# A change to a kernel

A Trainium2 kernel in raw Bass. Each change is traced through the code before it is run; then its result is given, and at the end why.

## The inputs

From the reference program:

~~~python
D_MODEL = 2048
BATCH = 1
SEQ = 256
DEPTH = 1
ATT_HEADS = 16
ATT_KV_HEADS = 2
HEAD_DIM = 64
ATT_WIDTH = ATT_HEADS * HEAD_DIM
KV_WIDTH = ATT_KV_HEADS * HEAD_DIM
GROUP = ATT_HEADS // ATT_KV_HEADS
WINDOW = 128
BLOCK = 128
ROT_DIM = HEAD_DIM // 4
ROPE_THETA = 500000.0
HG_HEADS = 8
HG_EXPAND = 128
HG_HEAD_V = 128
HG_F_WIDTH = HG_HEADS * HG_EXPAND
HG_V_WIDTH = HG_HEADS * HG_HEAD_V
CHUNK = 64
N_LB = DEPTH + 1
FFN_HIDDEN = ((8 * D_MODEL // 3 + 255) // 256) * 256
N_MOD = 6
IN_COLS = ATT_WIDTH + 2 * KV_WIDTH + 2 * HG_F_WIDTH + 2 * HG_V_WIDTH + 2 * D_MODEL
EPS = 1e-6
MIX_WIDTH = D_MODEL
HEAD_DIM_2 = 128
ATTN_WIDTH = MIX_WIDTH // 2
ATTN_HEADS = ATTN_WIDTH // HEAD_DIM_2
POOL_WIDTH = MIX_WIDTH - ATTN_WIDTH
POOL_WINDOWS = (2, 4, 8, 16)
POOL_GROUPS = len(POOL_WINDOWS)
POOL_GROUP_WIDTH = POOL_WIDTH // POOL_GROUPS
IN_WIDTH = 3 * ATTN_WIDTH + POOL_WIDTH
MOBA_BLOCK = 256
MOBA_TOPK = 3
Q_CHUNK = 64
REL_BUCKETS = 32
REL_MAX_DIST = 1024
NEG = -1e30
def setup_inputs(seed=0):
    out = dict(first_inputs(seed))
    for name, value in second_inputs(seed + 1).items():
        if name != "x":
            out[name + "_2"] = value
    return out
def setup_inputs(seed=0):
    import zlib
    import numpy as np
    out = dict(_drawn_inputs(seed))
    spreads = {}
    factors = {'attn_sinks': 2.972,
     'hg_lower_bounds': 3.87,
     'hg_norm': 3.149,
     'attn_norm_g_2': 5.415,
     'q_norm_g_2': 8.0,
     'k_norm_g_2': 8.0,
     'ffn_norm_g_2': 4.986,
     'conv_b_2': 8.0}
    for name, (base, spread) in spreads.items():
        noise = np.random.default_rng([zlib.crc32(name.encode()), seed]).standard_normal(out[name].shape)
        drawn = base * np.exp(spread * noise) if base else spread * noise
        out[name] = __import__('jax').numpy.asarray(drawn.astype(out[name].dtype))
    for name, factor in factors.items():
        out[name] = (out[name] * factor).astype(out[name].dtype)
    return out
~~~

## The kernel

This version passes the check below. Parts that the changes do not touch are left out, as marked.

~~~python
import math
import numpy as np
import concourse.bass as bass
from concourse import mybir
from contextlib import ExitStack
F32 = mybir.dt.float32
R32 = mybir.dt.float32r
BF16 = mybir.dt.bfloat16
I32 = mybir.dt.int32
ALU = mybir.AluOpType
ACT = mybir.ActivationFunctionType
AX = mybir.AxisListType
ds = bass.ds
P = 128
S = 256
D = 2048
DT = D // P
# ... lines 18 to 20 left out
HGH = 8
# ... lines 22 to 39 left out
PAR = {}
_n = 0
for _name, _w in (("c", DT), ("b_ada", 6 * DT), ("g_pre_mix", DT), ("g_post_mix", DT), ("g_pre_ffn", DT),
                  ("g_post_ffn", DT), ("sinks", HEADS1), ("lb0", HGH), ("lb1", HGH), ("hg_norm", 1),
# ... lines 44 to 48 left out
CON = {}
# ... lines 50 to 106 left out
class Job:
    def __init__(self, name, iters, groups, ada=(), korder=None, by_k=False, slow=0):
        self.korder, self.slow = korder, slow
        self.name, self.iters, self.groups, self.ada = name, iters, groups, list(ada)
# ... lines 111 to 115 left out
        self.ends = {p: g for p, (g, c) in enumerate(self.where) if c == self.chunks[g] - 1}
        self.done = {g: p + 1 for p, g in self.ends.items()}
        assert iters == 1 or (self.n % RING == 0 and len(groups) % 2 == 0)
def two_block_kernel(nc, xT, params, cons, level_in, count_in, hot_in, rel_bias, pos, w_ada, w_in, w_attn, w_hgrn, w_out,
                     w_ffn_in, w_ffn_out, w_in2, pool_w, w_out2, w_up, w_down, out, stop_after=None):
    ctx = ExitStack()
    with ctx:
# ... lines 123 to 154 left out
        X = place("X", [P, DT, 2 * S], R32)
        cursor[0] += 32
        mx, mx1, negm, den, es = [place(n, [P, 2, 4]) for n in ("mx", "mx1", "negm", "den", "es")]
        lbc = place("lbc", [P, 6, HGH])
        REG = (cursor[0] + 63) // 64 * 64 + 96
# ... lines 160 to 166 left out
        proj = place("proj", [P, NP1, S], at=REG)
        QA, KA, VA, QH, FH, IH, GH = 0, 8, 9, 10, 18, 26, 34
        HQ, HF, HI, HG = 10, 11, 12, 13
        heads4 = proj[:, HQ:NP1, :].rearrange("p (h f) s -> p h f s", f=4)
# ... lines 171 to 266 left out
        S1 = {n: sem("a1_" + n) for n in ("trig", "tab", "swap", "kr", "dup", "dupo", "vt", "vo", "qswap", "qr",
                                          "s", "mx", "e", "es", "pn", "pt", "pto", "pv", "hi", "lo", "kv_now", "step")}
        SH = {n: sem("hg_" + n) for n in ("act", "prep", "ln", "cp", "d", "exp", "pr", "ma", "o", "oo", "sq", "ss", "rs", "full", "hi", "lo", "lbm", "lbe", "s", "vx", "m", "mo", "lr", "g1", "g2", "k", "cum", "pq", "rk", "nm")}
        S2 = {n: sem("a2_" + n) for n in ("sq", "ss", "rs", "qk", "vt", "vo", "row", "rowo", "dr", "hk", "s", "mx", "e",
                                          "pn", "pt", "pto", "pv", "ao", "hi", "lo", "mix", "mixp", "step", "unit", "pw", "pwm", "pfu", "phi", "plo")}
# ... lines 272 to 283 left out
        jobs = [
# ... lines 285 to 288 left out
            Job("gh", 4, [wide(w_in, 0, DT, GATE_H, 2 * CW), wide(w_in, 0, DT, GATE_H + CW, 2 * CW)]),
# ... lines 290 to 309 left out
        for n, j in enumerate(jobs):
# ... lines 311 to 313 left out
            r += j.iters * j.n
            h += j.iters * j.n
            G += j.iters * len(j.groups)
            j.a0 = a
            j.blocks = len(j.ada) // DT
            m += j.iters * j.blocks + j.slow
            a += j.iters * len(j.ada)
        J = {j.name: j for j in jobs}
        gate_landed = [0] * GATE_RING
        for j in jobs:
            if j.ada:
                j.ring = len(GATES[j.name][1])
                j.gate_before = list(gate_landed)
                for n in range(j.ring):
                    gate_landed[n] += j.iters * len(j.ada) // j.ring
# ... lines 329 to 343 left out
        def landing_of(j, i, q):
# ... lines 345 to 350 left out
            return landing(j.prev, j.prev.iters - 1, j.prev.n - RING + q)
# ... lines 352 to 368 left out
        def head_turns(name, i):
            return (4, 6, 7) if name == "m1" and not is_first(i) else (2, 4, 5)
        def sum_at(j, b):
            return 13 if b < j.blocks - 1 else None
        def all_sums(j):
            return sums_done(j, j.iters - 1, len(j.groups) - 1)
# ... lines 375 to 381 left out
        def is_static(v):
            return isinstance(v, int)
        def is_first(v):
            return is_static(v) and v == 0
        def turns(eng, n, body):
            body(0)
            if n == 2:
                body(1)
            elif n > 2:
                with eng.Fori(1, n) as i:
                    body(i)
        def all_turns(eng, j, body, peel=False):
            if peel and j.iters > 2:
                body(j, 0, False)
                with eng.Fori(1, j.iters - 1) as i:
                    body(j, i, False)
            elif j.iters == 2:
                body(j, 0, False)
            elif j.iters > 2:
                with eng.Fori(0, j.iters - 1) as i:
                    body(j, i, False)
            body(j, j.iters - 1, True)
# ... lines 404 to 431 left out
        def P_(name, a=0, b=None):
            lo, hi = PAR[name]
            return par[:, lo + a:(hi if b is None else lo + b)]
        def C_(name, a=0, b=None):
            lo, hi = CON[name]
            return con[:, lo + a:(hi if b is None else lo + b)]
        @block.sync
        def _(sp):
# ... lines 440 to 443 left out
            def load(j, i, k, src):
                s = slot_of(j, k)
                sp.wait_ge(raw_used, landing(j, i, k) - RING + 1)
                if not is_static(i):
# ... lines 448 to 460 left out
            def load_slow(j, i, kk):
                n, slots = SLOW[j.name][0], slow_w[j.name]
                k, s = DT * n + 4 * i + kk, kk % len(slots)
                if is_first(i) and kk == 0:
                    sp.wait_ge(ada_mm, j.m0 + j.iters * j.blocks)
                    sp.wait_ge(gate_used, J["hg"].a0 + J["hg"].iters * len(J["hg"].ada))
                if kk >= len(slots) or not is_first(i):
                    sp.wait_ge(slow_used, k - len(slots) + 1)
                if not is_static(i):
                    sp.sem_inc(sp_parted, 1)
                c0 = (j.m0 + j.iters * j.blocks) * GATE_CB
                sp.dma_start(slots[s][:, :], ada_v[:, ds(4 * i + kk, 1), c0:c0 + GATE_CB].rearrange("p k n -> p (k n)")
                             ).then_inc(slow_in[j.name][s], 16)
            def load_gate(j, i, k):
# ... lines 475 to 483 left out
                if not is_static(i):
# ... lines 485 to 487 left out
            def job_turn(j, i, final):
                if is_first(i) and j.name == "out":
                    sp.wait_ge(SH["lo"], HGH)
# ... lines 491 to 516 left out
        def _(pool):
# ... lines 518 to 520 left out
            if runs("out"):
                pool.wait_ge(pe_chunk, chunks_done(J["wh"], J["wh"].iters - 1, 1))
# ... lines 523 to 546 left out
        def _(act):
# ... lines 548 to 569 left out
            def job(j, after=None, side=None, funcs=None, peel=False):
                if funcs:
                    act.preload_act_table(funcs)
                def turn(j, i, final):
                    for p in range(j.n):
                        nxt = ahead(j, i, p, final)
                        if nxt and not split_late(j, p, final):
                            high(j, i, p)
                        if side:
                            side(i, p, final)
                        if p in j.ends and j.next is None and final and p == j.n - 1:
                            for t in range(2):
                                act.wait_ge(pe_chunk, chunks_done(j, i, j.ends[p]) + t)
                                nc.scalar.activation(half[:, bank_of(j, j.ends[p]) // 2, t, :],
                                                     psg[:, bank_of(j, j.ends[p]) + t, CW:2 * CW], ACT.Copy
                                                     ).then_inc(half_ready, 1)
                        elif p in j.ends:
                            g = j.ends[p]
                            take_half(j, i, g)
                            if after:
                                after(i, g)
                all_turns(act, j, turn, peel)
# ... lines 592 to 618 left out
            def pair_squares(j, sqb, summed):
                def side(i, p, final):
                    if p == 1 and not is_first(i):
                        summed(i - 1, 3)
                        pair_square(sqb, y, 8 * i - 2)
                    if p - 2 in j.ends and p != 1:
                        g = j.ends[p - 2]
                        summed(i, g)
                        pair_square(sqb, y, 8 * i + 2 * g)
# ... lines 628 to 646 left out
            def first_operand(q):
                act.wait_ge(mod_ready, q + 1)
                for t in range(4 * q, 4 * q + 4):
                    ins = nc.scalar.activation(X[:, t, 0:S], x1[:, t, :], ACT.Identity, scale=coef[:, 0, t:t + 1],
# ... lines 651 to 667 left out
                def side(i, p, final):
                    if p == 0:
                        load(3)
                    if p < 15 and p % 5 == 0:
                        rows_out(2 * (p // 5) + 2)
                    if p < 15 and p % 5 == 4:
                        rows_out(2 * (p // 5) + 3)
                    if p == 19:
                        rows_out(8)
                    if p == 18:
                        act.wait_ge(S1["vt"], 1)
                        for b in range(4):
                            g = pss[:, 3, 0:S].rearrange("p (a g d) -> p g a d", a=2, g=2)[:, b // 2]
                            ins = nc.scalar.activation(v4[:, b, :, :], g, ACT.Copy)
                        ins.then_inc(S1["vo"], 1)
# ... lines 683 to 690 left out
            def head_inputs(h):
                nc.scalar.activation(hg_l[:, :], one(proj[:, ds(4 * h + HF, 1), :]), ACT.Ln, bias=eps_col[:, 1:2]
                                     ).then_inc(SH["ln"], 1)
                nc.scalar.activation(hg_q[:, :], one(proj[:, ds(4 * h + HQ, 1), :]), ACT.Copy)
                nc.scalar.activation(hg_v[:, :], one(proj[:, ds(4 * h + HI, 1), :]), ACT.Copy).then_inc(SH["cp"], 1)
            def head_decay(h):
                act.wait_ge(SH["d"], h + 1)
                nc.scalar.activation(decay[:, :, :], decay[:, :, :], ACT.Exp).then_inc(SH["exp"], 1)
            def head_rstd(h):
                act.wait_ge(SH["ss"], h + 1)
                nc.scalar.activation(o_rs[:, :], pss[:, 3, 0:S], ACT.Ln, scale=1.0 / P, bias=eps_col[:, 0:1]
                                     ).then_inc(SH["lr"], 1)
                act.wait_ge(SH["lr"], h + 1)
                nc.scalar.activation(o_rs[:, :], o_rs[:, :], ACT.Exp, scale=-0.5).then_inc(SH["rs"], 1)
            def head_high(h):
# ... lines 706 to 712 stand in the diff
                    act.wait_ge(SH["s"], h + 1)
                    nc.scalar.activation(v_rows[:, :, :].rearrange("p a s -> p (a s)"), pss[:, 2, 0:S], ACT.Copy)
                    nc.scalar.activation(s_all[0:CH, 1:6:4, :], pss[0:CH, 2, S:S + P].rearrange("p (a s) -> p a s", a=2), ACT.Copy)
                    nc.scalar.activation(s_all[:, 2:4, :].rearrange("p a s -> p (a s)"), pss[:, 2, S + P:2 * S], ACT.Copy
                                         ).then_inc(SH["vx"], 1)
                    if not ends:
                        apart()
                        head_inputs(h + 1)
                if p == 2 and not begins:
                    head_high(h - 1)
                if p == 3:
# ... lines 724 to 730 stand in the diff
                if p == turns_[1] and not ends:
                    head_decay(h + 1)
            def sigmoid(t, n):
                nc.scalar.activation(t, t, ACT.Exp, scale=-1.0).then_inc(SH["g1"], 1)
                act.wait_ge(SH["g1"], n + 1)
                apart()
                nc.scalar.activation(t, t, ACT.Ln, bias=ones[:, 0:1]).then_inc(SH["g2"], 1)
                act.wait_ge(SH["g2"], n + 1)
                apart()
                nc.scalar.activation(t, t, ACT.Exp, scale=-1.0).then_inc(gate_ready, 1)
            if runs("hg"):
                act.wait_ge(S1["dupo"], 1)
                act.wait_ge(S1["vo"], 1)
                act.wait_ge(SH["oo"], 1)
# ... lines 745 to 787 left out
            if runs("m1"):
                def side(i, p, final):
                    if is_first(i) and p == 0:
                        gate_function(J["hg"].iters - 1, 3)
                        act.preload_act_table_set("natural_log_exp_and_others")
                    head_side(i, head_turn(i, p), is_first(i), False, head_turns("m1", i))
                    if p in (4, 10):
                        g = 0 if p == 4 else 2
                        act.wait_ge(ps_free, sums_done(J["m1"], i, g))
                        apart()
                        sigmoid(proj[:, ds(4 * i + g, 2), :], 2 * i + g // 2)
                job(J["m1"], None, side, peel=True)
            if runs("gh"):
                def gate_sigmoid(i, g):
                    act.wait_ge(ps_free, sums_done(J["gh"], i, g))
# ... lines 803 to 816 stand in the diff
                    n = 2 * i + g
                    act.wait_ge(full_ready, n + 1)
                    apart()
                    nc.scalar.activation(merged[:, ds(2 * n, 2), 0:S], full[:, :, :], ACT.Copy).then_inc(fhi_ready, 1)
                job(J["wh"], after)
            def swiglu_after(j, tb, sb, fb, k0):
                def after(i, g):
                    if g == 0:
                        act.wait_ge(ps_free, sums_done(j, i, g))
                        nc.scalar.activation(sb[:, :, :], tb[:, :, :], ACT.Silu).then_inc(gate_ready, 1)
                    else:
                        act.wait_ge(full_ready, k0 + i + 1)
                        apart()
                        nc.scalar.activation(hid[:, ds(2 * i, 2), 0:S], fb[:, :, :], ACT.Copy).then_inc(fhi_ready, 1)
# ... lines 831 to 850 left out
            if runs("out"):
# ... lines 852 to 854 left out
                high(J["out"], J["out"].iters - 1, J["out"].n - 1)
# ... lines 856 to 864 left out
                for t in range(DT):
                    act.wait_ge(nrm_full, t + 1)
                    nc.scalar.activation(X[:, t, 0:S], sq_mix[:, t, :], ACT.Identity, bias=mod[:, 3 * DT + t:3 * DT + t + 1]
                                         ).then_inc(nrm_hi, 1)
            if runs("up1a"):
# ... lines 870 to 876 left out
                high(J["dn1b"], J["dn1b"].iters - 1, J["dn1b"].n - 1)
                row_rstd()
            def two_high(n):
                act.wait_ge(y_ready, 5 + n + 1)
                for t in range(2 * n, 2 * n + 2):
                    ins = nc.scalar.activation(X[:, t, 0:S], x_res[:, t, :], ACT.Copy, scale=P_("attn_norm_g_2", t, t + 1))
# ... lines 883 to 887 left out
            if runs("in2q"):
                for n in range(4):
                    two_high(n)
                def side(i, p, final):
                    if p < 4 and is_first(i):
                        two_high(p + 4)
                        two_squares(p)
                    if i == 1 and p == 0:
                        row_rstd()
# ... lines 897 to 918 left out
                def side(i, p, final):
                    if i == 0:
                        head_roots(0, p)
                job(J["in2k"], None, side)
                def side(i, p, final):
                    if i == 0:
                        head_roots(1, p)
                    elif p == 1:
                        exponentials(0)
                    elif p == 6:
                        turned_probs(0)
                job(J["in2v"], None, side)
                def pool_out(n, *windows):
# ... lines 932 to 938 left out
                    lo, hi = 2 * min(windows), 2 * max(windows) + 2
                    nc.scalar.activation(hid[:, 16 + lo:16 + hi, 0:S], pful[:, lo:hi, :], ACT.Copy).then_inc(S2["phi"], 1)
                def side(i, p, final):
                    if i == 0:
                        if p == 2:
                            exponentials(1)
                        if p == 7:
                            turned_probs(1)
                        return
                    if p == 2:
                        act.wait_ge(S2["vt"], 1)
                        nc.scalar.activation(v2_rows[:, :, :, :].rearrange("p a h d -> p (a h d)"), flat3(pss[:, :, :]), ACT.Copy
                                             ).then_inc(S2["vo"], 1)
                    if p == 4:
                        act.wait_ge(S2["pv"], 2)
                        nc.scalar.activation(proj2[:, V2:V2 + 8, :], pss[:, :, :].rearrange("p t (a s) -> p (t a) s", a=2),
                                             ACT.Copy).then_inc(S2["ao"], 1)
                    if p == 5:
                        act.wait_ge(S2["ao"], 1)
                        nc.scalar.activation(hid[:, 0:8, 0:S], proj2[:, V2:V2 + 8, :], ACT.Copy).then_inc(S2["hi"], 1)
                    if p == 6:
                        pool_out(1, 3, 2)
                job(J["in2p"], None, side)
                pool_out(2, 1)
            if runs("out2"):
                def pair_high(t):
                    for a in range(2):
                        o = PAR["ffn_norm_g_2"][0] + a
                        ins = nc.scalar.activation(X[:, ds(t + a, 1), 0:S].rearrange("p a s -> p (a s)"),
# ... lines 968 to 971 left out
                def side(i, p, final):
                    if p == 1 and is_first(i):
                        pool_out(3, 0)
                    if p == 1 and not is_first(i):
                        act.wait_ge(add_done, 8 + 2 * i)
                        apart()
                        pair_high(4 * i - 2)
                    if p == 5:
                        act.wait_ge(add_done, 9 + 2 * i)
                        apart()
                        pair_high(4 * i)
# ... lines 983 to 986 left out
                def side(i, p, final):
                    if p == 2 and is_first(i):
                        row_rstd()
                        act.preload_act_table(ACT.Silu)
# ... lines 991 to 995 left out
        def _(dve):
# ... lines 997 to 1019 left out
            def last_tiles(j, g):
                b = bank_of(j, g)
                for t in range(2):
                    d = x_res[:, 14 + t, :]
                    dve.wait_ge(half_ready, group_no(j, j.iters - 1, g) + t + 1)
# ... lines 1025 to 1042 left out
            def slow_step(j, i, kk):
# ... lines 1044 to 1049 left out
                if is_first(i) and kk == 0:
                    dve.wait_ge(ada_mm, j.m0 + j.iters * j.blocks)
# ... lines 1052 to 1065 left out
            def job(j, dest, after=None, side=None, peel=False):
                def turn(j, i, final):
                    for p in range(j.n):
# ... lines 1069 to 1073 left out
                        if j.name in LATE and p == 3 and is_first(i):
                            gate_result(J[LATE[j.name]].m0 + J[LATE[j.name]].iters * J[LATE[j.name]].blocks - 1)
# ... lines 1076 to 1083 left out
                        if p == 3 and is_first(i) and j.prev is not None and j.prev.slow:
                            gate_result(j.prev.m0 + j.prev.iters * j.prev.blocks)
                        early = j.name == "m1" and is_first(i) and p == 9
                        if early:
                            take_sum(j, i, j.ends[p], dest(i, j.ends[p]))
                        if side:
                            side(i, p, final)
                        if p in j.ends and j.next is None and final and p == j.n - 1:
                            last_tiles(j, j.ends[p])
                        elif p in j.ends:
                            g = j.ends[p]
# ... lines 1095 to 1098 left out
                all_turns(dve, j, turn, peel or bool(j.ada or j.slow or (j.prev is not None and j.prev.slow)))
                if j.name == "out":
                    gate_result(j.m0 + j.iters * j.blocks - 1)
# ... lines 1102 to 1135 left out
            def first_low(q):
                t = slice(4 * q, 4 * q + 4)
                dve.wait_ge(nrm_hi, q + 1)
                nc.vector.tensor_tensor(X[:, t, S:2 * S], sq1[:, t, :], X[:, t, 0:S].bitcast(F32), ALU.subtract
# ... lines 1140 to 1145 left out
            nc.vector.tensor_copy(ident_bf[:, :], C_("ident")).then_inc(S1["lo"], 1)
# ... lines 1147 to 1185 left out
            if runs("qkv"):
# ... lines 1187 to 1189 left out
                def side(i, p, final):
                    if p < 15 and p % 5 == 1:
                        first_scale(p // 5 + 1)
                    if p == 3:
                        bounds()
                    if p == 18:
                        here(nc.vector.tensor_tensor(kr[:, :], proj[:, KA, :], cosk[:, :], ALU.mult))
                        dve.wait_ge(S1["swap"], 1)
                        here(nc.vector.tensor_tensor(ang[:, :], pss[:, 0, 0:S], sink_[:, :], ALU.mult))
                        nc.vector.tensor_tensor(kr[:, :], kr[:, :], ang[:, :], ALU.add).then_inc(S1["kr"], 1)
                job(J["qkv"], lambda i, g: proj[:, KA:KA + 2, :] if g % 5 == 0 else proj[:, 2 * (g % 5) - 2:2 * (g % 5), :], after, side)
                first_result(8)
            cum = decay[:, 6, :]
            def head_begin(h):
                dve.wait_ge(SH["ln"], h + 1)
                nc.vector.tensor_scalar(hg_k[:, :], proj[:, ds(4 * h + HF, 1), :].rearrange("p a s -> p (a s)"), -1.0, 1.0,
# ... lines 1206 to 1231 left out
            def head_scores(h):
# ... lines 1233 to 1237 left out
                nc.vector.tensor_reduce(s_in[:, :, :], masked[:, :, :, :].rearrange("p l a t -> p a t l"), AX.X, ALU.add
                                        ).then_inc(SH["m"], 1)
            def head_full(h):
                dve.wait_ge(SH["act"], 12)
                dve.wait_ge(SH["rs"], h + 1)
                nc.vector.scalar_tensor_tensor(o_sb[:, :], o_sb[:, :], P_("hg_norm"), o_rs[:, :], ALU.mult, ALU.mult
                                               ).then_inc(SH["nm"], 1)
                dve.wait_ge(SH["nm"], h + 1)
                nc.vector.tensor_tensor(o_sb[:, :], o_sb[:, :], proj[:, ds(4 * h + HG, 1), :].rearrange("p a s -> p (a s)"),
                                        ALU.mult).then_inc(SH["full"], 1)
            def head_low(h):
                dve.wait_ge(SH["hi"], h + 1)
                x = hgrn_x[:, ds(h, 1), :].rearrange("p a s -> p (a s)")
                nc.vector.tensor_tensor(x[:, S:2 * S], o_sb[:, :], x[:, 0:S].bitcast(F32), ALU.subtract).then_inc(SH["lo"], 1)
            def head_side(h, p, begins, ends, turns_):
                if p == 1:
                    if not begins:
                        head_full(h - 1)
                    head_scores(h)
                if p == turns_[0] and not ends:
                    head_begin(h + 1)
                if p == 3 and not begins:
                    head_low(h - 1)
                if p == turns_[2] and not ends:
                    head_products(h + 1)
            if runs("hg"):
                SN = 7
                sn = [0]
                def side(b, p, final):
# ... lines 1267 to 1275 left out
                    if p == 1:
                        q2 = proj[:, ds(2 * b, 2), :]
# ... lines 1278 to 1282 left out
                    if p == 5:
                        dve.wait_ge(S1["s"], b + 1)
                        nc.vector.tensor_reduce(mx[:, 0, :], pss[:, :, 0:P], AX.X, ALU.max)
                        step(nc.vector.tensor_reduce(mx[:, 1, :], pss[:, :, P:3 * P], AX.X, ALU.max))
# ... lines 1287 to 1296 left out
                    if p == 15:
                        dve.wait_ge(S1["hi"], b + 1)
                        nc.vector.tensor_tensor(attn_x[:, ds(2 * b, 2), S:2 * S], pss[:, 0, :].rearrange("p (a s) -> p a s", a=2),
                                                attn_x[:, ds(2 * b, 2), 0:S].bitcast(F32), ALU.subtract).then_inc(S1["lo"], 1)
                        assert sn[0] == SN, sn
                def after(i, g):
                    if g == 2:
                        dve.wait_ge(SH["act"], 3 * i + 2)
                        for a in range(2):
                            t = proj[:, ds(8 * i + HF + 4 * a, 1), :]
# ... lines 1307 to 1310 left out
            if runs("m1"):
                dve.wait_ge(level_ld, 16)
                def after(i, g):
                    if g % 2:
                        n = 2 * i + g // 2
                        d = proj[:, ds(2 * n, 2), :]
                        dve.wait_ge(gate_ready, n + 1)
                        dve.wait_ge(ps_free, sums_done(J["m1"], i, g))
                        nc.vector.tensor_tensor(d, d, u_a[:, :, :], ALU.mult).then_inc(mul_done, 1)
                def side(i, p, final):
                    if is_first(i) and p == 0:
                        here(nc.vector.memset(s_all[CH:P, 0:5:4, :], 0.0))
                        head_products(0)
# ... lines 1324 to 1333 stand in the diff
                    n = 2 * i + g
                    dve.wait_ge(ps_free, sums_done(J["wh"], i, g))
                    nc.vector.tensor_tensor(u_h[:, :, :], u_h[:, :, :], proj[:, ds(2 * n + DT, 2), :], ALU.mult).then_inc(mul_done, 1)
                    dve.wait_ge(mul_done, n + 9)
                    nc.vector.tensor_tensor(full[:, :, :], u_h[:, :, :], proj[:, ds(2 * n, 2), :], ALU.add).then_inc(full_ready, 1)
                    dve.wait_ge(fhi_ready, n + 1)
                    nc.vector.tensor_tensor(merged[:, ds(2 * n, 2), S:2 * S], full[:, :, :],
                                            merged[:, ds(2 * n, 2), 0:S].bitcast(F32), ALU.subtract).then_inc(opnd_ready, 1)
                job(J["wh"], lambda i, g: u_h[:, :, :], after)
            def residual(dst, coefs, k, first):
                rsn[0] += 1
                dve.wait_ge(rs_ready, rsn[0])
                for q in range(4):
# ... lines 1347 to 1365 left out
            def pairs_scaled(j, sqb, coefs):
                n0 = PAIRS[j.name]
                def side(i, p, final):
                    k = None
                    d = 3 if j.name == "out" else 4
                    if p == d - 1 and i == 1:
                        k = 3
                    if p - d in j.ends:
                        k = 4 * i + j.ends[p - d]
                    if k is not None:
                        pair_scaled(n0 + k + 1, 2 * k, coefs)
                        if k > 0:
                            pair_added(j, sqb, k)
# ... lines 1379 to 1385 left out
            if runs("out"):
# ... lines 1387 to 1392 left out
                low(J["out"], J["out"].iters - 1, J["out"].n - 1)
# ... lines 1394 to 1411 left out
                def unit_low(t):
                    dve.wait_ge(nrm_hi, 4 + t + 1)
                    dve.wait_ge(nrm_full, t + 1)
                    nc.vector.scalar_tensor_tensor(X[:, t, S:2 * S], sq_mix[:, t, :], M(3)[:, t:t + 1],
                                                   X[:, t, 0:S].bitcast(F32), ALU.add, ALU.subtract).then_inc(nrm_out, 1)
# ... lines 1417 to 1440 left out
            if runs("up1a"):
# ... lines 1442 to 1448 left out
                low(J["dn1b"], J["dn1b"].iters - 1, J["dn1b"].n - 1)
# ... lines 1450 to 1456 left out
            def two_low(n):
                dve.wait_ge(nrm_hi, 20 + n + 1)
                dve.wait_ge(y_ready, 5 + n + 1)
                for t in range(2 * n, 2 * n + 2):
                    ins = nc.vector.scalar_tensor_tensor(X[:, t, S:2 * S], x_res[:, t, :], P_("attn_norm_g_2", t, t + 1),
                                                         X[:, t, 0:S].bitcast(F32), ALU.mult, ALU.subtract)
# ... lines 1463 to 1471 left out
            if runs("in2q"):
# ... lines 1473 to 1482 left out
                def side(i, p, final):
                    if i == 0 and p < 4:
                        if p < 3:
                            two_add(p + 5)
                        two_low(p + 4)
                    for q in ((1, 2) if p == 4 else (3,) if p == 5 else ()) if i == 0 else ():
                        dve.wait_ge(sq_ready, 9 + q + 1)
                        if q > 1:
                            dve.wait_ge(quarter_acc, q - 1)
                        nc.vector.tensor_tensor(sq[:, 0:4, :], sq[:, 0:4, :], sq[:, 4 * q:4 * q + 4, :], ALU.add
                                                ).then_inc(quarter_acc, 1)
# ... lines 1494 to 1501 left out
                def maxima(b):
                    dve.wait_ge(S2["s"], b + 1)
                    nc.vector.tensor_reduce(mx2[:, 0, :], pss[:, :, 0:P], AX.X, ALU.max)
                    here(nc.vector.tensor_reduce(mx2[:, 1, :], pss[:, :, P:3 * P], AX.X, ALU.max))
# ... lines 1506 to 1512 left out
                def side(i, p, final):
                    if i == 0 and p == 1:
                        dve.wait_ge(S2["row"], 1)
                        nc.vector.memset(bias_row[0:HEADS2, S:], NEG).then_inc(S2["rowo"], 1)
                        nc.vector.tensor_copy(bias_row[0:HEADS2, 0:S], pss[0:HEADS2, 0, 0:S]).then_inc(S2["rowo"], 1)
                        here(nc.vector.tensor_scalar(den2[:, 0, 0:1], P_("q_norm_g_2"), P ** -0.5, None, ALU.mult))
                    if i == 0 and p == 5:
                        unit_heads(0)
                job(J["in2k"], lambda i, g: proj2[:, 4 * i + 2 * g + K2:4 * i + 2 * g + K2 + 2, :], unit_rows(J["in2k"], K2), side)
                def side(i, p, final):
                    if i == 0 and p == 5:
                        unit_heads(1)
                    if i == 1 and p == 0:
                        maxima(0)
                    if i == 1 and p == 3:
                        shares(0)
# ... lines 1529 to 1541 left out
                def pool_low(n, lo, hi):
                    dve.wait_ge(S2["phi"], n)
                    nc.vector.tensor_tensor(hid[:, 16 + lo:16 + hi, S:2 * S], pful[:, lo:hi, :],
                                            hid[:, 16 + lo:16 + hi, 0:S].bitcast(F32), ALU.subtract).then_inc(S2["plo"], 1)
                def side(i, p, final):
                    if i == 0 and p == 1:
                        maxima(1)
                    if i == 0 and p == 4:
                        shares(1)
                    if i == 1 and p == 4:
                        dve.wait_ge(level_ld, 32)
                        pool_mean(1, 1)
                    if i == 1 and p == 6:
                        dve.wait_ge(S2["hi"], 1)
                        nc.vector.tensor_tensor(hid[:, 0:8, S:2 * S], proj2[:, V2:V2 + 8, :], hid[:, 0:8, 0:S].bitcast(F32),
                                                ALU.subtract).then_inc(S2["lo"], 1)
# ... lines 1558 to 1561 left out
            if runs("out2"):
                def pair_low(n, t):
                    dve.wait_ge(pair_hi, n)
                    for a in range(2):
                        o = PAR["ffn_norm_g_2"][0] + a
                        xt = X[:, ds(t + a, 1), :].rearrange("p a s -> p (a s)")
# ... lines 1568 to 1575 left out
                def side(i, p, final):
                    if p == 1 and is_first(i):
                        pool_low(3, 0, 2)
                    if p == 3 and not is_first(i):
                        pair_low(2 * i, 4 * i - 2)
                        pair_added_at(i, 0)
                    if p == 7:
                        pair_low(2 * i + 1, 4 * i)
                        if not is_first(i):
                            pair_added_at(i, 1)
# ... lines 1586 to 1621 left out
                def side(i, p, final):
                    if i == 0 and p < 4:
                        t = slice(4 * p, 4 * p + 4)
                        here(nc.vector.tensor_tensor(x_res[:, t, :], x_res[:, t, :], y[:, t, :], ALU.add))
                job(J["dn2b"], lambda i, g: t_g[:, :, :], add_y(J["dn2b"], x_res), side)
        @block.tensor
        def _(pe):
# ... lines 1629 to 1635 left out
            def slow_sum(j):
# ... lines 1637 to 1639 left out
                pe.wait_ge(ada_out, j.m0 + j.iters * j.blocks)
                gate_sum(slow_acc)
            def job(j, xs, ready=None, side=None, tile=lambda kk: kk, ready_k=None, k0=lambda g: 0):
                def turn(i):
                    for p in range(j.n):
# ... lines 1645 to 1652 left out
                        for k, t in ([(k, t) for t in range(2) for k in range(KC)] if by_tile else
# ... lines 1654 to 1659 left out
                                lo = w_lo[:, s, k, t * P:(t + 1) * P]
                                o = psg[:, b + t, :]
                                if kk < kt - 1:
                                    mm(o, hi, x[:, at, :], kk == 0, False)
                                    ins = mm(o[:, 0:S], lo, x[:, at, 0:S], False, False)
                                else:
                                    mm(o[:, 0:S], lo, x[:, at, 0:S], False, False)
# ... lines 1667 to 1671 left out
                        if side:
                            side(i, p)
                        if j.ada and p == 2 and not is_first(i):
                            gate_block(j, i - 1, j.blocks - 1)
                        if p == 2 and is_first(i) and j.prev is not None and j.prev.slow:
                            slow_sum(j.prev)
                        if j.name in LATE and p == 2 and is_first(i):
                            gate_block(J[LATE[j.name]], J[LATE[j.name]].iters - 1, J[LATE[j.name]].blocks - 1)
                        for b_ in range(j.blocks):
                            if p == sum_at(j, b_):
                                gate_block(j, i, b_)
                def gate_block(j, i, b):
                    pe.wait_ge(gate_used, j.a0 + i * len(j.ada) + DT * (b + 1))
# ... lines 1685 to 1691 stand in the diff
                for _ in range(n):
                    nc.tensor.matmul(pss[:, 1, 0:3 * P], ident_bf[:, :], band_bf[:, :], start=True, stop=True,
                                     skip_group_check=True)
            nrm = [0]
            def early_sum(j, sqb):
                def side(i, p):
                    if i == 1 and p == j.n // 2:
                        norm_sum(sqb, (0, 1))
                    if i == 1 and p == j.n - 2:
                        norm_sum(sqb, (2,))
                return side
            def pairs_sum(name, sqb):
                pe.wait_ge(pair_acc, ACCS[name] + 6)
# ... lines 1705 to 1774 left out
            if runs("qkv"):
# ... lines 1776 to 1778 left out
                def side(i, p):
# ... lines 1780 to 1797 left out
                    if p == 17:
                        mm(pss[:, 0, 0:S], C_("rope_swap"), proj[:, KA, :]).then_inc(S1["swap"], 1)
                        for a in range(2):
                            ins = nc.tensor.transpose(pss[:, 3, a * P:(a + 1) * P], proj[:, VA, a * P:(a + 1) * P], C_("ident"))
# ... lines 1802 to 1807 left out
                job(J["qkv"], lambda g: X, ready, side, k0=lambda g: 4 * (g // 5))
            if runs("hg"):
                def side(b, p):
                    if p == 0:
# ... lines 1812 to 1814 left out
                        mm(pss[:, 1, :], C_("rope_swap"), proj[:, ds(2 * b, 2), :].rearrange("p a s -> p (a s)")
                           ).then_inc(S1["qswap"], 1)
                    if p == 4:
                        pe.wait_ge(ada_out, 2 * b + J["hg"].m0 - 1)
                        pe.wait_ge(S1["lo"], b + 1)
# ... lines 1820 to 1835 left out
                            for a in range(3):
                                ins = nc.tensor.transpose(pss[:, hh, a * P:(a + 1) * P], probs[:, hh, a * P:(a + 1) * P],
                                                          C_("ident"))
                        ins.then_inc(S1["pt"], 1)
                    if p == 13:
                        pe.wait_ge(S1["pto"], b + 1)
                        for pair in range(2):
                            for n in range(3):
                                for hh in (2 * pair, 2 * pair + 1):
                                    r0 = HD1 * (hh % 2)
                                    o = pss[r0:r0 + HD1, 0, pair * S:(pair + 1) * S]
                                    ins = nc.tensor.matmul(o[:, P * (n > 0):P * (n > 0) + P], v_now[:, n // 2, :],
                                                           probs_t[:, hh, n * P:(n + 1) * P], start=n < 2, stop=n != 1,
# ... lines 1849 to 1855 stand in the diff
                        nc.tensor.transpose(pss[:, 2, a * P:(a + 1) * P], hg_v[:, a * P:(a + 1) * P], C_("ident"))
                    pe.wait_ge(SH["rk"], h + 1)
                    for n in range(7):
                        for c in range(4):
                            t = slice(c * CH, (c + 1) * CH)
                            l, r_ = (decay[:, n, t], Pq[:, n, t]) if n < 6 else (hg_k[:, t], hg_q[:, t])
                            o = (n % 4) * P + (c // 2) * CH
                            mm(pss[(c % 2) * CH:(c % 2 + 1) * CH, n // 4, o:o + CH], l, r_)
                    for a in range(2):
                        mm(pss[0:CH, 2, S + a * CH:S + (a + 1) * CH], decay[:, 7, 2 * a * CH:(2 * a + 1) * CH],
                           Pq[:, 6, (2 * a + 1) * CH:(2 * a + 2) * CH])
                    pe.wait_ge(SH["pr"], h + 1)
                    mm(pss[:, 2, S + P:2 * S], r_c[:, :], p_c[:, :]).then_inc(SH["s"], 1)
                if p == 5:
                    pe.wait_ge(SH["m"], h + 1)
                    pe.wait_ge(SH["vx"], h + 1)
                    pe.wait_ge(SH["mo"], h + 1)
                    rows_ = s_all[:, :, :].rearrange("p a s -> p (a s)")
# ... lines 1874 to 1880 stand in the diff
            if runs("m1"):
                def side(i, p):
                    if is_first(i) and p == HEAD_WAIT - 1:
                        pe.wait_ge(S1["lo"], 5)
# ... lines 1885 to 1891 stand in the diff
                        pe.wait_ge(SH["lo"], 4 * c + 4)
                job(J["wh"], lambda g: hgrn_x, ready)
            def operand_ready(k0):
                def ready(g, c):
                    if g == 0:
                        pe.wait_ge(opnd_ready, k0 + 2 * c + 2)
                return ready
            if runs("out"):
                job(J["out"], lambda g: merged, operand_ready(0))
                pairs_sum("out", sq_mix)
                keep_warm(18)
                pe.wait_ge(rs_ready, nrm[0])
                for n, (a, b) in enumerate(MIX_PARTS):
# ... lines 1905 to 1910 left out
            if runs("up1a"):
# ... lines 1912 to 1914 left out
                job(J["up1a"], lambda g: X, None, None, ready_k=x_tile)
                job(J["dn1a"], lambda g: hid, operand_ready(8))
                job(J["up1b"], lambda g: X)
# ... lines 1918 to 1920 left out
            if runs("in2q"):
                def side(i, p):
                    if i == 1 and p == 0:
                        pe.wait_ge(rs_ready, nrm[0])
                        quarters_sum(sq)
# ... lines 1926 to 1928 left out
                job(J["in2q"], lambda g: X, None, side, ready_k=x_pair)
# ... lines 1930 to 1965 left out
                def side(i, p):
                    if i == 0 and p == 0:
                        pe.wait_ge(misc_in, 48)
                        mm(pss[0:HEADS2, 0, 0:S], relb[0:BUCKETS, :], hot[0:BUCKETS, :]).then_inc(S2["row"], 1)
                    if i == 0 and p == 2:
                        pe.wait_ge(S2["rowo"], 2)
                        head_sums(0)
                job(J["in2k"], lambda g: X, None, side)
                def side(i, p):
                    if i == 0 and p == 2:
                        pe.wait_ge(S2["rs"], 1)
                        head_sums(1)
                    if i == 0 and p == 7:
                        pe.wait_ge(S2["qk"], 2)
                        pe.wait_ge(S2["hk"], 16)
                        scores(0)
                    if i == 1 and p == 5:
                        turned(0)
                job(J["in2v"], lambda g: X, None, side)
# ... lines 1985 to 2011 left out
                job(J["in2p"], lambda g: X, None, side)
            if runs("out2"):
                def ready(g, c):
                    if (g, c) == (0, 0):
                        pe.wait_ge(S2["lo"], 1)
# ... lines 2017 to 2020 left out
                def side(i, p):
                    if p == 1 and is_first(i):
                        pe.wait_ge(S2["mix"], 2)
                        pool_mix(0)
                job(J["out2"], lambda g: hid, ready, side, lambda kk: kk if kk < 8 else kk + 8)
            if runs("up2a"):
# ... lines 2027 to 2029 left out
                def side(i, p):
                    if p == 2 and is_first(i):
                        pairs_sum("out2", sq_up)
                job(J["up2a"], lambda g: X, ready, side)
                job(J["dn2a"], lambda g: hid, operand_ready(30))
                job(J["up2b"], lambda g: X)
                job(J["dn2b"], lambda g: hid, operand_ready(42))
def kernel(**inputs):
# ... lines 2038 to 2043 left out
    packed = {
# ... lines 2045 to 2047 left out
        "lb0": cols(f["hg_lower_bounds"][0], HGH), "lb1": cols(f["hg_lower_bounds"][1], HGH),
# ... lines 2049 to 2072 left out
~~~

## The check

Each version is built for the chip and then run in the instruction-level simulator with its race detector on. The run must end, and the outputs must be finite and agree with the reference within bounds. A version can fail by a data race, a semaphore race, a deadlock, NaN or inf, wrong values, a read of memory that it has not written, or a refusal by the build. The simulator fills memory that was never written with NaN and refuses most reads of bytes that still belong to an earlier tile. The race detector takes semaphore waits and drains, with what follows from them, as order. Queue order serves between TensorE's matmuls and transposes, except in the row-tile case below; on another engine it does not order a compute instruction's write after an earlier compute instruction's read, whatever the distance. It also counts as data races, when nothing orders them, two engines on one PSUM bank and 32-partition quadrant, reads included; two matmuls from different row tiles of one tiling mode into one bank and quadrant; and two Pool instructions in which different Q7 cores both read or both write the same 16 partitions, the cores being counted from each operand's start partition. A wait on an engine's compute instruction covers its earlier compute instructions. Most reads of SBUF or PSUM bytes last written under another tensor's name are refused, padding included.

## Change 1, to the kernel above

~~~diff
--- before.py
+++ after.py
@@ -706,7 +706,7 @@
                 act.wait_ge(SH["full"], h + 1)
                 apart()
                 nc.scalar.activation(one(hgrn_x[:, ds(h, 1), 0:S]), o_sb[:, :], ACT.Copy).then_inc(SH["hi"], 1)
-            def head_side(h, p, begins, ends, turns_):
+            def head_side(h, p, begins, ends, turns_, o_turn=6):
                 if p == 0 and not begins:
                     head_rstd(h - 1)
                 if p == 1:
@@ -724,7 +724,7 @@
                     act.wait_ge(SH["m"], h + 1)
                     nc.scalar.activation(s_all[CH:P, 1:6:4, :], s_in[CH:P, :, :], ACT.Copy)
                     nc.scalar.activation(s_all[0:CH, 0:5:4, :], s_in[0:CH, :, :], ACT.Copy).then_inc(SH["mo"], 1)
-                if p == 6:
+                if p == o_turn:
                     act.wait_ge(SH["o"], h + 1)
                     nc.scalar.activation(o_sb[:, :], pss[:, 0, 0:S], ACT.Copy)
                     nc.scalar.activation(o_sq[:, :], pss[:, 0, 0:S], ACT.Square).then_inc(SH["sq"], 1)
@@ -803,14 +803,16 @@
                     apart()
                     sigmoid(proj[:, ds(4 * i + 2 * g + DT, 2), :], 2 * i + g + 8)
                 def side(i, p, final):
-                    head_side(i + 4, p, False, final, head_turns("gh", i))
+                    head_side(i + 4, p, False, final, head_turns("gh", i), 5)
                     if p == 0 and not is_first(i):
                         gate_sigmoid(i - 1, 1)
-                    if p == 4:
+                    if p == 5:
                         gate_sigmoid(i, 0)
+                    if p == 6 and final:
+                        head_rstd(HGH - 1)
+                    if p == 7 and final:
+                        head_high(HGH - 1)
                 job(J["gh"], None, side, None, True)
-                head_rstd(HGH - 1)
-                head_high(HGH - 1)
                 gate_sigmoid(J["gh"].iters - 1, 1)
             if runs("wh"):
                 def after(i, g):
@@ -1324,10 +1326,13 @@
                     head_side(i, head_turn(i, p), is_first(i), False, head_turns("m1", i))
                 job(J["m1"], lambda i, g: u_a[:, :, :] if g % 2 else proj[:, ds(4 * i + g, 2), :], after, side, True)
             if runs("gh"):
-                job(J["gh"], lambda i, g: proj[:, ds(4 * i + 2 * g + DT, 2), :], None,
-                    lambda i, p, final: head_side(i + 4, p, False, final, head_turns("gh", i)))
-                head_full(HGH - 1)
-                head_low(HGH - 1)
+                def side(i, p, final):
+                    head_side(i + 4, p, False, final, head_turns("gh", i))
+                    if p == 6 and final:
+                        head_full(HGH - 1)
+                    if p == 7 and final:
+                        head_low(HGH - 1)
+                job(J["gh"], lambda i, g: proj[:, ds(4 * i + 2 * g + DT, 2), :], None, side)
             if runs("wh"):
                 dve.wait_ge(gate_ready, 16)
                 def after(i, g):
@@ -1685,7 +1690,11 @@
                     own = j.name == "hg" and b == 0
                     pe.wait_ge(ada_out, j.m0 + j.blocks * i + b - own)
                     gate_sum(GATES[j.name][0][b], own)
-                turns(pe, j.iters, turn)
+                if j.name == "gh":
+                    turns(pe, j.iters - 1, turn)
+                    turn(j.iters - 1)
+                else:
+                    turns(pe, j.iters, turn)
                 if j.name == "out":
                     gate_block(j, j.iters - 1, j.blocks - 1)
             def keep_warm(n):
@@ -1849,7 +1858,7 @@
                                                            skip_group_check=True)
                         ins.then_inc(S1["pv"], 1)
                 job(J["hg"], lambda g: X, None, side)
-            def head_side(h, p, late):
+            def head_side(h, p, late, ss_turn=7):
                 if p == 0:
                     pe.wait_ge(SH["cp"], h + 1)
                     for a in range(2):
@@ -1874,7 +1883,7 @@
                     mm(pss[:, 0, 0:S], v_rows[:, 0, :], rows_[:, 0:S], True, False)
                     ins = mm(pss[:, 0, P:S], v_rows[:, 1, :], rows_[:, S:S + P], False, True)
                     ins.then_inc(SH["o"], 1)
-                if p == 7:
+                if p == ss_turn:
                     pe.wait_ge(SH["sq"], h + 1)
                     pe.wait_ge(ada_out, J["hg"].m0 + 8 + late)
                     mm(pss[:, 3, 0:S], ones[:, :], o_sq[:, :]).then_inc(SH["ss"], 1)
@@ -1885,7 +1894,7 @@
                     head_side(i, head_turn(i, p), 0)
                 job(J["m1"], lambda g: attn_x if g % 2 else X, None, side)
             if runs("gh"):
-                job(J["gh"], lambda g: X, None, lambda i, p: head_side(i + 4, p, 1))
+                job(J["gh"], lambda g: X, None, lambda i, p: head_side(i + 4, p, 1, 6 if is_static(i) and i == J["gh"].iters - 1 else 7))
             if runs("wh"):
                 def ready(g, c):
                     if g == 0:
~~~

### Trace

1. Hunks in order.
- ACT `head_side` gains `o_turn=6`.
- The copy and square of `pss[:, 0, 0:S]` into `o_sb` and `o_sq` (increments `SH["sq"]`) run at `p == o_turn`.
- ACT `gh` side passes 5. `gate_sigmoid(i, 0)` moves from p 4 to p 5. On the final turn `head_rstd(7)` runs at p 6 and `head_high(7)` at p 7, instead of after the job.
- DVE `gh`: `head_full(7)` and `head_low(7)` move to p 6 and p 7 of the final turn.
- PE `job`: for `gh`, `turns(pe, 3, turn)` then `turn(3)`.
- PE `head_side` gains `ss_turn=7`; `gh` passes 6 when i is the static 3. This touches `pss` bank 3 and `SH["ss"]`.

2. PE loop count. `turns` with n = 3 runs `body(0)`, then `Fori(1, 3)` for 1 and 2; `turn(3)` follows. That gives four trips, heads 4, 5, 6, 7, as before. Is a static nonzero index acceptable in `turn`? Jobs with two iterations already call `body(1)` with an int, and `is_first(3)` is false, so first-trip branches stay off. The ss test is false for static 0 and for the loop register, and true only for 3. `SH["ss"]` is incremented once per trip: 5, 6, 7, 8. The count is unchanged.

3. Shape of a turn. Two groups with ends at p 3 and p 7 fit the printed p values (`SH["ss"]` at 7, `gate_sigmoid` after group 0). PE runs the chunk's matmuls, then `side`. ACT runs `high(j, i, p)` for the chunk ahead, then `side`, then `take_half` at an end. How far ahead is that? After "out" exactly one postponed split is issued, `high(J["out"], iters - 1, n - 1)`, and likewise one `low`. So the lead is one chunk: turn p splits p+1. The bodies of `high` and `low` are left out.

4. Deadlock at p 5, ordinary trip. ACT waits `SH["o"]` h+1 in turn 5. PE posts it in its p 5 side after `SH["m"]` (DVE p 1), `SH["vx"]` (ACT p 1) and `SH["mo"]` (ACT p 3). The chunk 5 matmuls need splits from ACT and DVE turn 4. DVE turn 5 runs `head_products(h + 1)`, whose exponential comes from ACT turn 4 (`turns_[1]` = 4). Nothing there waits for what ACT does in turn 5 after its split. After `SH["o"]`, `gate_sigmoid(i, 0)` waits for the group 0 sum, taken by DVE in turn 3. The cycle does not exist.

5. Deadlock on the last trip, i = 3, h = 7.
- ACT p 5 posts sq = 8.
- PE p 6: chunk 6, split in turn 5, then `pe.wait_ge(SH["sq"], 8)`, and posts ss = 8.
- ACT p 6: splits chunk 7, waits ss 8, posts lr 8 and rs 8.
- DVE p 6: `head_full(7)` waits rs 8, posts nm and full 8. DVE turn 5 has already split chunk 6.
- ACT p 7: `head_high(7)` waits full 8, posts hi 8. DVE p 7: `head_low(7)` waits hi 8, posts lo 8, then takes group 1's sum.
- ACT's `take_half` follows `head_high`, and `gate_sigmoid(3, 1)` waits for a sum that DVE takes after `head_low`.

Would DVE's low half of chunk 7 be placed behind `head_full(7)`? Even so that wait needs only PE p 6, which needs chunk 6. The chain advances every time.

6. The lost order on `o_sb`. Formerly ACT passed `gate_sigmoid(i, 0)` at p 4, whose wait on group 0's sum proves that DVE finished turn 3, including `head_low(h - 1)`, which reads `o_sb`. Now the write `activation(o_sb[:, :], pss[:, 0, 0:S], ACT.Copy)` comes first. Does another chain order it? Its wait is `SH["o"]` h+1. `SH["m"]` alone covers only DVE p 1, before `head_low` at p 3, and is not enough. But PE posts o after its chunk 5 matmuls, which read `w_lo` written by DVE in turn 4, behind `head_low` in turn 3. So DVE turn 3 → low of chunk 5 → PE chunk 5 → o → ACT copy is ordered. This rests on the one-chunk lead deduced in step 3. For i = 0, `head_low(3)` is at DVE p 3 as well.

7. `o_sq`. Its previous reader is the ss matmul of h-1; ACT passed `act.wait_ge(SH["ss"], ...)` in `head_rstd(h - 1)` at p 0. `o_rs` on the last trip: its earlier reader is `head_full(6)` at DVE p 1, and ACT waited full 7 in `head_high(6)` at p 2, before `head_rstd(7)` at p 6. In-place Exp has the `lr` wait. Both are covered.

8. PSUM. The Trainium skill's PSUM page demands that two engines on one bank and quadrant be ordered, reads included. Bank 0: ACT reads after o; the next PE write into it is the next trip's p 0 scores, after PE waited sq at p 7. Bank 3: PE writes it at p 6, and ACT reads after ss 8. The gate sums are guarded by the kept wait on `ada_out`, and `gh` has no `ada`. Bank 2 was read at p 1. For `head_full(7)` both tensors are in SBUF. No conflict appears.

9. Final head data. `head_full(7)` reads `proj[4*7 + HG]` = tile 41. The `gh` sums go to tiles 4i+2g+16, at most 31, so no overwrite. `o_sb` was written by ACT before sq 8 and ss 8, so rs 8 covers it. `head_high(7)` writes `hgrn_x` tile 7 at p 7 of the last trip; heads 3 to 6 write the same tensor while `gh` reads `X`. The placement of `hgrn_x` is left out, and nothing printed shows tile 7 over live bytes.

10. Semaphore counts and table functions. `gate_sigmoid` order is still (0,0), (0,1), (1,0) ... (3,1), so g1 values 2i+g+8 keep rising one by one. Its `g1` wait is ACT's own. `SH["sq"]`, `SH["rs"]`, `SH["full"]`, `SH["hi"]` each have one incrementing engine and still end at 8. `wh` waits lo at 4c+4, up to 8, all posted in the last turn. Functions are Exp, Ln, Copy and Square as before, merely interleaved differently.

11. Weighing. No wait is removed; the moved ones form a forward chain. The riskiest new access is ACT's p 5 write of `o_sb` against DVE's `head_low(h - 1)`, closed by `act.wait_ge(SH["o"], h + 1)` together with PE's dependence on chunk 5's low half. What remains is the unseen lead of the splitting and the placement of `hgrn_x`. The forecast is that the version passes.

Verdict before the run: it passes the check (chance of passing: 88 in 100).

### Result

The version failed with a data race.

~~~text
RaceCondition: Single-core race (core 0)
WRITE(o_sb_118) without proper synchronization with prior op READ(o_sb_118) which is DVE instruction #643, but this WRITE is only synchronized with DVE instructions through #640.
Prior Instruction I-7662 : DVE TensorTensor wait:S[hg_hi]>=4 out=[dt.float32r@hgrn_x_87_set+1792:[[4096, 128], [1, 256]]] in=[dt.float32@o_sb_118_set:[[256, 128], [1, 256]], dt.float32@hgrn_x_87_set+1536:[[4096, 128], [1, 256]]] op=AluOpType.subtract  update:S[hg_lo]++1
Current Instruction I-3755 : ACT Activation wait:S[hg_o]>=5 out=[dt.float32@o_sb_118_set:[[256, 128], [1, 256]]] in=[dt.float32@pss_set:[[2048, 128], [1, 256]], 0, 1, 0] func=ActivationFunctionType.Copy 
~~~

## Trying a fix

The message names ACT's Copy into `o_sb`, waiting `hg_o` >= 5, so h = 4. The prior op is DVE #643, the subtract of `head_low(3)`: it waits `hg_hi` >= 4 and makes `hg_lo` 4. ACT is ordered only behind DVE #640. Formerly `gate_sigmoid(i, 0)` at p 4 waited for group 0's sum, taken by DVE after `head_low(h - 1)` in turn 3; the copy at p 6 followed. `o_turn` 5 puts the copy first. `SH["m"]` covers only DVE turn 1, and step 6's chain through chunk 5's low half ends too early: likely the lead exceeds one chunk. ACT needs `SH["lo"]` >= h before the copy. Only `gh` lost the order, so the wait belongs in its side; `m1` keeps turn 6.

~~~diff
--- before.py
+++ after.py
@@ -804,4 +804,6 @@
                     sigmoid(proj[:, ds(4 * i + 2 * g + DT, 2), :], 2 * i + g + 8)
                 def side(i, p, final):
+                    if p == 5:
+                        act.wait_ge(SH["lo"], i + 4)
                     head_side(i + 4, p, False, final, head_turns("gh", i), 5)
                     if p == 0 and not is_first(i):
~~~

`head_low(h - 1)` raises `SH["lo"]` to h = i + 4, so the wait orders every `gh` copy after that read. DVE posts it in turn 3, needing ACT's `hi` from turn 2, so no cycle forms. The next increment follows ACT's later `hi`, so no semaphore race arises. On the last trip `rs` and `full` order the moved `o_sb` accesses. A second fault in left-out splitting code, hidden by the first, is the remaining risk and looks small. Chance of passing: 90 in 100.

The patched version passed the check.

The run confirms that the one added wait closes the reported race and the check found no second fault; the patched version was not run on a chip. It cures the fault: ACT's copy may no longer start before `head_low(h - 1)` has read `o_sb`, and the rest of the change stays. A splitting lead of more than one chunk is a guess at left-out lines, and the pass does not test it.

## Why change 1 failed

A write must be ordered after another engine's last read of the same buffer. The rule comes from the message, and the Trainium skill's architecture overview states that engines synchronize only through semaphores. Before the change the `ps_free` wait inside `gate_sigmoid` gave that order. On a chip a late DVE would subtract from head 4's values and spoil head 3's low half. The hazard is real; how often it strikes is not run.

The trace in hindsight. Step 6 went wrong. It found the exact pair and the lost `ps_free` order, then closed it with "DVE turn 3 → low of chunk 5 → PE chunk 5 → o → ACT copy is ordered".

That rested on step 3's "the lead is one chunk", inferred from the single postponed `high(J["out"], J["out"].iters - 1, J["out"].n - 1)`. That call shows which split is postponed there, not how far ahead splits run in general. The message refutes the chain, since nothing that ACT had waited for reached as far as the read.

The printed code offered `SH["m"]` at p 1, the `SH["d"]` wait of `head_decay(h + 1)`, apparently for DVE's p 2, and the displaced `ps_free` wait. No printed line closed the gap against `head_low` at p 3, so the pair should have stayed open as the leading fault.

Step 4 uses the same lead ("splits from ACT and DVE turn 4"), though its finding of no deadlock stands. Step 5 places its splits by the same lead. Step 11's "No wait is removed" passes over a wait that now comes after the write it guarded, and its claim that the `o_sb` pair is closed by `act.wait_ge(SH["o"], h + 1)` and chunk 5's low half repeats the error of step 6. Step 10 is wrong that the `SH["lo"]` counts which `wh` waits for are all posted in the last turn: `head_low(3)` posts 4 in the first trip of `gh`, and only 8 comes from the moved `head_low(7)`. Its finding that the counts are reached stands.

To carry over. When a write to a single buffer moves to an earlier turn, list the waits it used to stand behind and find, for the other engine's last read, a wait still ahead of it that covers that read. Do not close the pair with an inferred prefetch distance.
